# A change to a kernel

A Trainium2 kernel in Tile for eight cores. Each change is traced through the code before it is run; then its result is given, and at the end why.

## The inputs

From the reference program:

~~~python
D_MODEL = 1024
BATCH = 1
SEQ = 512
DEPTH = 2
HEAD_DIM = 64
SWA_HEADS = 6
SWA_KV_HEADS = 2
SWA_GROUP = SWA_HEADS // SWA_KV_HEADS
SWA_WINDOW = 128
DIL_WINDOWS = (128, 512, 2048)
DIL_RATES = (1, 4, 16)
DIL_GROUPS = 3
DIL_HEADS_PER_GROUP = 2
DIL_HEADS = DIL_GROUPS * DIL_HEADS_PER_GROUP
MEM_HEADS = 4
MEM_LEN = 256
N_BUCKETS = 32
MAX_DISTANCE = 2048
SELF_HEADS = SWA_HEADS + DIL_HEADS
FFN_DIM = 2816
BLOCK = 128
N_BRANCH = 3
N_SANDWICH = 6
EPS = 1e-6
A_Q = SWA_HEADS * HEAD_DIM
A_KV = SWA_KV_HEADS * HEAD_DIM
B_W = DIL_HEADS * HEAD_DIM
C_W = MEM_HEADS * HEAD_DIM
P_IN = A_Q + 2 * A_KV + 3 * B_W + C_W
kernel_name = "hybrid_swa_dilated_memory_macaron_block"
_drawn_inputs = setup_float32
def setup_float32(seed: int = 0) -> dict:
    key = jax.random.key(0)
    ks = jax.random.split(key, 20)
    f32 = jnp.float32
    def nrm(k, shape, fan_in):
        return jax.random.normal(k, shape, f32) * (fan_in ** -0.5)
    return {
        "x": jax.random.normal(ks[0], (BATCH, SEQ, D_MODEL), f32),
        "mem": jax.random.normal(ks[1], (BATCH, MEM_LEN, D_MODEL), f32),
        "rel_bias": 0.5 * jax.random.normal(ks[2], (N_BUCKETS, SELF_HEADS), f32),
        "norm_gain": 1.0 + 0.05 * jax.random.normal(ks[3], (DEPTH, N_SANDWICH, D_MODEL), f32),
        "mem_norm_gain": 1.0 + 0.05 * jax.random.normal(ks[4], (DEPTH, D_MODEL), f32),
        "w_ffn1_in": nrm(ks[5], (DEPTH, D_MODEL, 2 * FFN_DIM), D_MODEL),
        "w_ffn1_out": nrm(ks[6], (DEPTH, FFN_DIM, D_MODEL), FFN_DIM),
        "w_in": nrm(ks[7], (DEPTH, D_MODEL, P_IN), D_MODEL),
        "sinks": 0.5 * jax.random.normal(ks[8], (DEPTH, SWA_HEADS), f32),
        "w_mem_kv": nrm(ks[9], (DEPTH, D_MODEL, 2 * C_W), D_MODEL),
        "w_gate": nrm(ks[10], (DEPTH, D_MODEL, N_BRANCH * D_MODEL), D_MODEL),
        "b_gate": 0.01 * jax.random.normal(ks[11], (DEPTH, N_BRANCH, D_MODEL), f32),
        "w_br_a": nrm(ks[12], (DEPTH, A_Q, D_MODEL), A_Q),
        "w_br_b": nrm(ks[13], (DEPTH, B_W, D_MODEL), B_W),
        "w_br_c": nrm(ks[14], (DEPTH, C_W, D_MODEL), C_W),
        "w_o": nrm(ks[15], (DEPTH, D_MODEL, D_MODEL), D_MODEL),
        "w_ffn2_in": nrm(ks[16], (DEPTH, D_MODEL, 2 * FFN_DIM), D_MODEL),
        "w_ffn2_out": nrm(ks[17], (DEPTH, FFN_DIM, D_MODEL), FFN_DIM),
    }
def setup_float32(seed=0):
    import zlib
    import numpy as np
    out = dict(_drawn_inputs(seed))
    spreads = {}
    factors = {'sinks': 5.46, 'b_gate': 8.0}
    for name, (base, spread) in spreads.items():
        noise = np.random.default_rng([zlib.crc32(name.encode()), seed]).standard_normal(out[name].shape)
        drawn = base * np.exp(spread * noise) if base else spread * noise
        out[name] = __import__('jax').numpy.asarray(drawn.astype(out[name].dtype))
    for name, factor in factors.items():
        out[name] = (out[name] * factor).astype(out[name].dtype)
    return out
def setup_inputs():
    return {k: jnp.asarray(v).astype(jnp.bfloat16) for k, v in setup_float32(0).items()}
~~~

## The kernel

This version passes the check below. Parts that the changes do not touch are left out, as marked.

~~~python
import numpy as np
from contextlib import ExitStack
from concourse import mybir, bass
BF = mybir.dt.bfloat16
F32 = mybir.dt.float32
ALU = mybir.AluOpType
ACT = mybir.ActivationFunctionType
AX = mybir.AxisListType
EPS = 1e-6
NEG = -1e30
RG = [list(range(8))]
H = 352
MT = [(0, 128), (128, 128), (256, 96)]
DEPTH = 2
TOP, LEN = 511, 1024
def input_shard_spec():
    A = ("core_a", "core_b", "hbm")
    return {
        "w_ffn1_out": (None, A, None),
        "w_ffn2_out": (None, A, None),
        "w_gate": (None, None, A),
# ... lines 22 to 27 stand in the diff
    large = max_exact + (np.log(d / np.float32(max_exact)) / np.float32(np.log(2048 / max_exact))
                         * np.float32(16)).astype(np.int32)
    large = np.minimum(large, 31)
    return np.where(dist < max_exact, dist, large)
def _onehot(valid):
    oh = np.zeros((33, LEN), np.float32)
    for u in range(LEN):
# ... lines 35 to 40 left out
def _consts():
# ... lines 42 to 48 left out
    ], axis=1).astype(bf)
    idx = np.arange(128)
    ident = np.eye(128, dtype=np.float32)
    flip = np.zeros((128, 128), np.float32)
# ... lines 53 to 56 left out
    return oh, np.concatenate([ident, flip, perm], axis=1).astype(bf), pair
def kernel(tc, ins, outs):
    nc = tc.nc
    out = outs[0]
    oh_np, id_np, pair_np = _consts()
    oh_d = nc.inline_tensor(oh_np, name="c_onehot")
    id_d = nc.inline_tensor(id_np, name="c_ident")
# ... lines 64 to 69 stand in the diff
        wp = es.enter_context(tc.sbuf_pool(name="wts", bufs=1))
        fw = es.enter_context(tc.sbuf_pool(name="ffnw", bufs=2))
        xp = es.enter_context(tc.sbuf_pool(name="xchg", bufs=1))
        wk = es.enter_context(tc.sbuf_pool(name="work", bufs=1))
        pp = es.enter_context(tc.psum_pool(name="mm", bufs=3))
        pt = es.enter_context(tc.psum_pool(name="tp", bufs=1))
        def mmt(h, shape=(128, 512), dt=F32):
            return pp.tile(list(shape), dt, name=f"mm{h}", tag=f"mm{h}")
        def tpt(h, shape, dt=BF):
            return pt.tile(list(shape), dt, name=f"tp{h}", tag=f"tp{h}")
        def wt(h, name, shape, dt, bufs=1):
            return wk.tile(list(shape), dt, name=f"{name}{h}", tag=f"{name}{h}", bufs=bufs)
        x, xbs = [], []
        for h in range(2):
            xb = wt(h, "xb", (128, 256), BF)
            src = ins["x"][0, bass.ds(pid * 32 + 256 * h, 32), :].rearrange("t (f c) -> (t f) c", f=4)
# ... lines 86 to 89 left out
        ident, flip, perm = idf[:, 0:128], idf[:, 128:256], idf[:, 256:384]
# ... lines 91 to 99 left out
        def pace(inst, n=1):
            for _ in range(n):
                if pending:
                    d = pending.pop(0)()
                    tc.add_manual_dep(d.ins, inst.ins.name, DEP, reason="pace weight loads")
        def queue_load(o, i):
            pending.append(lambda: nc.sync.dma_start(out=o, in_=i))
        def load_ffn(l, which):
            win, wout = ins[f"w_ffn{which}_in"], ins[f"w_ffn{which}_out"]
            wi = fw.tile([128, 8, 2, H], BF, name="wi", tag="wi")
            src = win[l].rearrange("(k p) (two n) -> p k two n", p=128, two=2)
            for k in range(8):
                queue_load(wi[:, k], src[:, k, :, bass.ds(pid * H, H)])
            wo = fw.tile([128, 3, 1024], BF, name="wo", tag="wo")
            for m, (o, n) in enumerate(MT):
# ... lines 115 to 130 stand in the diff
                queue_load(br[64 * hh:64 * hh + 64, 0:3, :],
                           ins["w_br_a"][l, 192 * hh:192 * hh + 192, :].rearrange("(i d) n -> d i n", d=64))
            b = ins["w_br_b"][l].rearrange("(k p) n -> p k n", p=128)
            for k in range(3):
                queue_load(br[:, 3 + k, :], b[:, k])
            b = ins["w_br_c"][l].rearrange("(k p) n -> p k n", p=128)
            for k in range(2):
                queue_load(br[:, 6 + k, :], b[:, k])
            o = wp.tile([128, 8, 1024], BF, name="w_o", tag="w_o")
            src = ins["w_o"][l].rearrange("(k p) n -> p k n", p=128)
            for k in range(8):
                queue_load(o[:, k], src[:, k])
            return br, o
        ffn_w = load_ffn(0, 1)
# ... lines 145 to 148 left out
        ones128 = cp.tile([128, 128], BF, name="ones128")
# ... lines 150 to 152 left out
        Qbs = []
# ... lines 154 to 167 left out
        def rstd_of(src, eps, h):
            junk = wt(h, "junk", (128, 256), BF)
            ss = wt(h, "ss", (128, 1), F32)
            nc.scalar.activation(junk[:], src, ACT.Square, accum_out=ss[:])
            p = tpt(h, (128, 1), F32)
            nc.tensor.matmul(p[:], lhsT=pairm[:], rhs=ss[:], start=True, stop=True)
            v = wt(h, "var", (128, 1), F32)
            nc.vector.tensor_scalar_add(v[:], p[:], eps)
# ... lines 176 to 183 stand in the diff
            for j in range(2):
                nc.tensor.transpose(tp[:, j, :], xn[:, 128 * j:128 * j + 128], ident)
            hT = wt(h, "hT", (128, 8, 32), BF)
            c0 = (l * 6 + i) * 8
            nc.vector.tensor_tensor(
                out=hT[:].rearrange("p (f j) t -> p j f t", f=4),
                in0=tp[:].rearrange("p j (f t) -> p j f t", f=4),
# ... lines 191 to 203 stand in the diff
                inc = 0
                for (dst, src, kind, pat) in pairs:
                    inc += cc.remote_dma_broadcast_einops(dst, src, remote_sem=s, sizes={"j": 8} if "(j p)" in pat else None, **{kind: pat})
                cc.wait_inc(s, inc, acquire=[p[0] for p in pairs])
        def gather_h(hT, h):
# ... lines 209 to 219 stand in the diff
                    last = nc.tensor.matmul(dst[0:n], lhsT=wi[:, k, two, o:o + n], rhs=hg[:, :, k, :],
                                            start=(k == 0), stop=(k == 7), skip_group_check=True)
                pace(last)
            def glu(pa, pb, n, m0, nm):
                t = wt(h, "glu", (128, 512), F32)
                w = 256 * nm
                nc.scalar.activation(t[0:n, 0:w], pa[0:n, 0:w], ACT.Tanh, scale=0.5)
                nc.vector.scalar_tensor_tensor(out=t[0:n, 0:w], in0=t[0:n, 0:w], scalar=1.0, in1=pa[0:n, 0:w],
                                               op0=ALU.add, op1=ALU.mult)
                nc.vector.tensor_tensor(out=hid[0:n, m0:m0 + nm, :].rearrange("p m t -> p (m t)"), in0=t[0:n, 0:w],
                                        in1=pb[0:n, 0:w], op=ALU.mult)
            pa, pb = mmt(h), mmt(h)
# ... lines 232 to 245 stand in the diff
                    o, n = MT[m]
                    for s in range(2):
                        c = 32 * (2 * s2 + s)
                        for f in range(4):
                            last = nc.tensor.matmul(po[32 * f:32 * f + 32, s, :], lhsT=hid[0:n, m, c:c + 32],
                                                    rhs=wo[0:n, m, 256 * f:256 * f + 256], start=(m == 0 and s == 0), stop=(m == 2),
                                                    tile_position=(0, 32 * f), skip_group_check=True)
                return last
            def done(po, s2):
                if s2 % 2:
                    nc.vector.tensor_copy(part[:, 2 * s2:2 * s2 + 2, :], po[:])
                else:
                    nc.scalar.copy(part[:, 2 * s2:2 * s2 + 2, :], po[:])
# ... lines 259 to 279 stand in the diff
            nc.vector.memset(relb[32:33, :], NEG)
            nc.sync.dma_start(out=relb[0:32, :], in_=ins["rel_bias"][:, :])
            scr = wp.tile([128, 8192], BF, name="scr", tag="w_br")
            nc.sync.dma_start(out=scr[0:33, 0:4 * LEN], in_=oh_d[:, :])
            for ty, (h0, h1) in enumerate(((0, 6), (6, 8), (8, 10), (10, 12))):
                n = h1 - h0
                vs = wt(ty % 2, "glu", (6, LEN), BF)
                for c in range(0, LEN, 512):
                    pv = mmt(1)
                    nc.tensor.matmul(pv[0:n, :], lhsT=relb[:, h0:h1], rhs=scr[0:33, ty * LEN + c:ty * LEN + c + 512],
                                     start=True, stop=True)
                    nc.vector.tensor_copy(vs[0:n, c:c + 512], pv[0:n, :])
                nc.sync.dma_start(out=vec_d[h0:h1, :], in_=vs[0:n, :])
            for h in range(2):
                nk = 256 * (h + 1)
                b = cp.tile([128, 3, nk], BF, name=f"bias{h}")
                for i in range(3):
                    for part_, (h0, hs) in enumerate(((i, 3), (6 + 2 * i, 1))):
                        for a in range(2):
                            base = vec_d[h0 + hs * a, bass.ds(TOP - 31 - 256 * h - pid * 32, nk)]
# ... lines 300 to 312 stand in the diff
            scr = wp.tile([128, 8192], BF, name="scr2", tag="w_o")
            memT = scr[:, 0:2048].rearrange("p (k m) -> p k m", k=8)
            mkv = scr[:, 2048:3072].rearrange("p (k n) -> p k n", k=8)
            nc.sync.dma_start(out=mkv, in_=ins["w_mem_kv"][0].rearrange("(k p) n -> p k n", p=128))
            for mt in range(2):
                mb = scr[:, 3072 + 1024 * mt:4096 + 1024 * mt]
                mn = scr[:, 5120 + 1024 * mt:6144 + 1024 * mt]
                nc.sync.dma_start(out=mb, in_=ins["mem"][0, 128 * mt:128 * mt + 128, :])
                ss = wt(mt, "mss", (128, 1), F32)
                nc.scalar.activation(mn, mb, ACT.Square, accum_out=ss[:])
                r = wt(mt, "mr", (128, 1), F32)
                nc.vector.tensor_scalar(out=r[:], in0=ss[:], scalar1=1.0 / 1024, scalar2=EPS, op0=ALU.mult, op1=ALU.add)
# ... lines 325 to 340 left out
            for l in range(2):
                vc = cp.tile([128, 2, 256], BF, name=f"vc{l}")
# ... lines 343 to 348 left out
        gB = cp.tile([128, 2, 3, 256], BF, name="gB")
# ... lines 350 to 352 left out
        def prep_small():
            ng = ins["norm_gain"]
            for l in range(2):
                for f in range(4):
                    v = ng[l, :, 256 * f:256 * f + 256].rearrange("(i two) c -> two i c", two=2)[1]
                    nc.scalar.dma_start(out=gB[32 * f:32 * f + 32, l, :, :], in_=v.partition_broadcast(32))
            for l in range(2):
                nc.sync.dma_start(out=brow[3 * l:3 * l + 3, :],
                                  in_=ins["b_gate"][l].rearrange("i (k p) -> (i k) p", p=128)[bass.ds(pid * 3, 3), :])
            snk = cp.tile([64, 6], BF, name="snk")
            for l in range(2):
                for hh in range(2):
                    nc.sync.dma_start(out=snk[32 * hh:32 * hh + 32, 3 * l:3 * l + 3],
                                      in_=ins["sinks"][l, 3 * hh:3 * hh + 3].partition_broadcast(32))
            nc.vector.tensor_scalar_mul(nsink[:], snk[:], -1.0)
# ... lines 368 to 411 stand in the diff
                gp = mmt(h, (128, 256))
# ... lines 413 to 446 stand in the diff
                        last = nc.tensor.matmul(od[64 * hh:64 * hh + 64, 32 * pr:32 * pr + 32], lhsT=v_of(t)[:, 64 * hh:64 * hh + 64],
                                                rhs=PT[:, t, c0 + 32 * hh:c0 + 32 * hh + 32], start=(t == 0), stop=(t == nt - 1),
                                                tile_position=(0, 64 * hh), skip_group_check=True)
                return last
            def dens(dcol, cols):
                for hh in range(2):
                    for n_, c in enumerate(cols[hh]):
                        last = nc.tensor.matmul(od[64 * hh:64 * hh + 64, 256 + 32 * dcol:288 + 32 * dcol], lhsT=ones[:], rhs=c,
# ... lines 455 to 485 stand in the diff
            nc.vector.tensor_reduce(mj[64:128, :], negm[64:128, 0:3], axis=AX.X, op=ALU.min)
# ... lines 487 to 492 stand in the diff
            nc.scalar.activation(ek[0:64, :], ek[0:64, :], ACT.Exp)
            Ds = wt(h, "Ds", (128, 3, 64), BF)
            for i in range(3):
# ... lines 496 to 529 stand in the diff
            acc = wt(h, "glu", (128, 2, 256), F32)
            for b, (k0, k1) in enumerate(((0, 3), (3, 6), (6, 8))):
                bp = mmt(h, (128, 256))
                for t in range(8):
# ... lines 534 to 610 stand in the diff
            exchange([(xg[:], xo[:], "repeat", "R p c -> S p R c")], h)
            o = out[0, 256 * h:256 * h + 256, :].rearrange("(r t) c -> t r c", r=8)
# ... lines 613 to 615 stand in the diff
~~~

## The check

Each version is built for the chip and then run in the instruction-level simulator with its race detector on. The run must end, and the outputs must be finite and agree with the reference within bounds. A version can fail by a data race, a semaphore race, a deadlock, NaN or inf, wrong values, a read of memory that it has not written, or a refusal by the build. The simulator fills memory that was never written with NaN and refuses most reads of bytes that still belong to an earlier tile. Tile gives a tile its slot at its first write; tiles of one tag take their slots in the order in which the code first writes them, while other ready work may be reordered; a deadlock over slots is found when the kernel is built. The race detector takes semaphore waits and drains, with what follows from them, as order. Queue order serves between TensorE's matmuls and transposes, except in the row-tile case below; on another engine it does not order a compute instruction's write after an earlier compute instruction's read, whatever the distance. It also counts as data races, when nothing orders them, two engines on one PSUM bank and 32-partition quadrant, reads included; two matmuls from different row tiles of one tiling mode into one bank and quadrant; and two Pool instructions in which different Q7 cores both read or both write the same 16 partitions, the cores being counted from each operand's start partition. A wait on an engine's compute instruction covers its earlier compute instructions. Most reads of SBUF or PSUM bytes last written under another tensor's name are refused, padding included.

## Change 1, to the kernel above

~~~diff
--- before.py
+++ after.py
@@ -22,6 +22,11 @@
         "w_mem_kv": ("core_a", None, ("core_b", "hbm")),
         "mem_norm_gain": ("core_a", None),
     }
+def _take(g, n):
+    for _ in range(n):
+        if next(g, 1) is not None:
+            return
+        yield
 def _bucket(dist):
     max_exact = 16
     d = np.maximum(dist, 1).astype(np.float32)
@@ -64,6 +69,13 @@
     pr_d = nc.inline_tensor(pair_np, name="c_pair")
     vec_d = nc.dram_tensor("bias_vecs", [12, LEN], BF)
     pid = nc.sync.partition_id()
+    g3, g6 = (pid >= 3), (pid >= 6)
+    o_q1 = 128 * pid - 64 * ((pid >= 1) + (pid >= 2)) + 384 * g3 + 768 * g6
+    o_q2 = o_q1 + 192 - 128 * g3
+    o_kv = 128 * pid + 384 + 512 * (pid >= 1) - 896 * (pid >= 4) + 768 * (pid >= 5)
+    o_q1 = o_q1.with_bounds(min_val=0, max_val=1920)
+    o_q2 = o_q2.with_bounds(min_val=64, max_val=1984)
+    o_kv = o_kv.with_bounds(min_val=384, max_val=1664)
     DEP = mybir.DependencyInfo(mybir.DependencyClass.Sync, mybir.DependencyReason.DATA)
     with ExitStack() as es:
         cp = es.enter_context(tc.sbuf_pool(name="const", bufs=1))
@@ -115,16 +127,19 @@
                 queue_load(wo[0:n, m, :], wout[l, o:o + n, :])
             return wi, wo
         def load_in(l):
-            t = wp.tile([128, 8, 2048], BF, name="w_in", tag="w_in")
             src = ins["w_in"][l].rearrange("(k p) n -> p k n", p=128)
-            for k in range(8):
-                queue_load(t[:, k, 0:1024], src[:, k, 0:1024])
-                queue_load(t[:, k, 1024:2048], src[:, k, 1024:2048])
+            tq = wp.tile([128, 8, 2, 64], BF, name="w_q", tag="w_q", bufs=2)
+            tk = wp.tile([128, 8, 128], BF, name="w_kv", tag="w_kv", bufs=2)
+            for k in range(0, 8, 4):
+                queue_load(tk[:, k:k + 4], src[:, k:k + 4, bass.ds(o_kv, 128)])
+            for k in range(0, 8, 4):
+                for a, o in enumerate((o_q1, o_q2)):
+                    queue_load(tq[:, k:k + 4, a], src[:, k:k + 4, bass.ds(o, 64)])
             g = wp.tile([128, 8, 384], BF, name="w_g", tag="w_g", bufs=2)
             src = ins["w_gate"][l].rearrange("(k p) n -> p k n", p=128)
             for k in range(0, 8, 2):
                 queue_load(g[:, k:k + 2], src[:, k:k + 2])
-            return t, g
+            return tk, tq, g
         def load_out(l):
             br = wp.tile([128, 8, 1024], BF, name="w_br", tag="w_br")
             for hh in range(2):
@@ -176,8 +191,7 @@
             r = wt(h, "rstd", (128, 1), F32)
             nc.gpsimd.tensor_tensor(out=r[:], in0=v[:], in1=mhalf[:], op=ALU.pow)
             return r
-        def prenorm_T(l, i, h):
-            r = rstd_of(x[h][:], EPS, h)
+        def pre_T(r, l, i, h):
             xn = wt(h, "xn", (128, 256), BF)
             nc.vector.tensor_scalar_mul(xn[:], x[h][:], r[:])
             tp = tpt(h, (128, 2, 128))
@@ -191,13 +205,6 @@
                 in1=gT[:, c0:c0 + 8].rearrange("p (f j) -> p j f", f=4).unsqueeze(3).to_broadcast([128, 2, 4, 32]),
                 op=ALU.mult)
             return hT
-        def postnorm_add(y, l, ii, half, yscale, h):
-            r = rstd_of(y, EPS * yscale * yscale, h)
-            t = wt(h, "pn", (128, 256), F32)
-            nc.vector.scalar_tensor_tensor(out=t[:], in0=y, scalar=r[:], in1=gB[:, l, ii, :],
-                                           op0=ALU.mult, op1=ALU.mult)
-            nc.vector.scalar_tensor_tensor(out=x[h][:], in0=t[:], scalar=0.5 if half else 1.0, in1=x[h][:],
-                                           op0=ALU.mult, op1=ALU.add)
         def exchange(pairs, stream):
             with tc.collective(replica_groups=RG, shared_outs=[p[0] for p in pairs], sems=1, stream=stream) as cc:
                 (s,) = cc.sems
@@ -209,11 +216,10 @@
             hg = xp.tile([128, 8, 8, 32], BF, name=f"hg{h}", tag=f"hg{h}")
             exchange([(hg[:], hT[:], "repeat", "R p k t -> S p R k t")], h)
             return hg
-        def ffn_pre(l, which, h):
-            return gather_h(prenorm_T(l, 0 if which == 1 else 4, h), h)
-        def ffn_in(hg, wts, h):
+        def ffn_in(hg, wts, h, res):
             wi, wo = wts
             hid = wt(h, "hid", (128, 3, 256), BF)
+            res["hid"] = hid
             def proj(dst, two, m):
                 o, n = MT[m]
                 for k in range(8):
@@ -232,14 +238,18 @@
             for two, p in ((0, pa), (1, pb)):
                 for m in range(2):
                     proj(p[:, 256 * m:256 * m + 256], two, m)
-            glu(pa, pb, 128, 0, 2)
+                    if (two, m) == (1, 1):
+                        glu(pa, pb, 128, 0, 2)
+                    yield
             pa2, pb2 = mmt(h, (128, 256)), mmt(h, (128, 256))
             proj(pa2, 0, 2)
+            yield
             proj(pb2, 1, 2)
             glu(pa2, pb2, 96, 2, 1)
-            return hid
-        def ffn_out(hid, wts, h):
+            yield
+        def ffn_out(res, wts, h):
             wi, wo = wts
+            hid = res["hid"]
             part = xp.tile([128, 8, 256], BF, name=f"part{h}", tag=f"part{h}")
             def mms(po, s2, ms):
                 for m in ms:
@@ -259,21 +269,43 @@
             pos = [mmt(h, (128, 2, 256)) for _ in range(2)]
             for s2 in range(2):
                 mms(pos[s2], s2, (0, 1))
+                yield
             for s2 in range(2):
                 pace(mms(pos[s2], s2, (2,)))
                 done(pos[s2], s2)
+            yield
             for s2 in (2, 3):
                 po = mmt(h, (128, 2, 256))
                 pace(mms(po, s2, (0, 1, 2)))
                 done(po, s2)
+                if s2 == 2:
+                    yield
             recv = xp.tile([128, 8, 256], BF, name=f"recv{h}", tag=f"recv{h}")
             exchange([(recv[:], part[:], "rearrange", "R p S c -> S p R c")], h)
-            return recv
-        def ffn_post(recv, l, which, h):
+            res["recv"] = recv
+            yield
+        def norms(y, l, ii, half, yscale, nxt, h, res):
+            r = rstd_of(y, EPS * yscale * yscale, h)
+            yield
+            t = wt(h, "pn", (128, 256), F32)
+            nc.vector.scalar_tensor_tensor(out=t[:], in0=y, scalar=r[:], in1=gB[:, l, ii, :],
+                                           op0=ALU.mult, op1=ALU.mult)
+            nc.vector.scalar_tensor_tensor(out=x[h][:], in0=t[:], scalar=0.5 if half else 1.0, in1=x[h][:],
+                                           op0=ALU.mult, op1=ALU.add)
+            if nxt is None:
+                return
+            ln, i = nxt
+            r = rstd_of(x[h][:], EPS, h)
+            yield
+            res["hg"] = gather_h(pre_T(r, ln, i, h), h)
+            yield
+        def ffn_post(res, l, which, h, nxt):
+            recv = res["recv"]
             y = mmt(h, (128, 256))
             for r in range(8):
                 nc.tensor.matmul(y[:], lhsT=ident, rhs=recv[:, r, :], start=(r == 0), stop=(r == 7))
-            postnorm_add(y[:], l, 0 if which == 1 else 2, True, 2.0, h)
+            yield
+            yield from norms(y[:], l, 0 if which == 1 else 2, True, 2.0, nxt, h, res)
         bias = []
         def prep_bias():
             relb = cp.tile([33, 12], BF, name="relb")
@@ -300,13 +332,7 @@
                             src = bass.AP(base.tensor, base.offset, [[1, 32], [1, nk]])
                             o0 = 64 * part_ + 32 * a
                             nc.sync.dma_start(out=b[o0:o0 + 32, i, :], in_=src)
-                bp = cp.tile([128, 3, nk], BF, name=f"biasp{h}")
-                for i in range(3):
-                    for a in range(h + 1):
-                        nc.gpsimd.tensor_copy(
-                            out=bp[:, i, 256 * a:256 * a + 256].rearrange("p (b r t) -> p b r t", b=2, r=8),
-                            in_=b[:, i, 256 * a:256 * a + 256].rearrange("p (r b t) -> p b r t", r=8, b=2))
-                bias.append((b, bp))
+                bias.append(b)
         memkv = cp.tile([128, 8, 256], BF, name="memkv")
         vcs = []
         def prep_mem():
@@ -368,44 +394,30 @@
             bps = tpt(1, (128, 6))
             nc.tensor.transpose(bps[:], brow[:], ident[0:6, 0:6])
             nc.vector.tensor_scalar_mul(bT[:], bps[:], 0.5)
-        st = [dict(), dict()]
-        def mix_pre(l, h):
-            st[h]["hT"] = prenorm_T(l, 2, h)
-            st[h]["hg"] = gather_h(st[h]["hT"], h)
-        def mix_kv(l, h, w_in, n_pace):
-            s = st[h]
-            hT = s["hT"]
-            kvp = mmt(h, (128, 256))
-            for t, c in enumerate((384, 1024, 1152, 1280)):
-                for k in range(8):
-                    last = nc.tensor.matmul(kvp[:, 32 * t:32 * t + 32], lhsT=w_in[:, k, c:c + 128], rhs=hT[:, k, :],
-                                            start=(k == 0), stop=(k == 7), skip_group_check=True)
+        KV = xp.tile([128, 2, 8, 256], BF, name="KV")
+        Vt = xp.tile([128, 2, 2, 4, 128], BF, name="Vt")
+        def mix_kvq(s, h, w_kv, w_q):
+            hg = s["hg"]
+            kvp, qp = mmt(h, (128, 256)), mmt(h, (128, 256))
             for k in range(8):
-                for v, c in enumerate((512, 1408, 1536, 1664)):
-                    last = nc.tensor.matmul(kvp[32 * v:32 * v + 32, 128:256], lhsT=hT[:, k, :], rhs=w_in[:, k, c:c + 128],
-                                            start=(k == 0), stop=(k == 7), tile_position=(0, 32 * v), skip_group_check=True)
-            pace(last, n_pace)
+                last = nc.tensor.matmul(kvp[:], lhsT=w_kv[:, k, :], rhs=hg[:, :, k, :], start=(k == 0), stop=(k == 7))
+            pace(last)
             ks = wt(h, "ks", (128, 256), BF)
-            nc.vector.tensor_copy(ks[:], kvp[:])
-            exchange([(s["K"], ks[:, 0:128], "repeat", "R p c -> S p R c"),
-                      (s["V"], ks[:, 128:256], "repeat", "R (j p) c -> S (R p) j c")], h)
-            qp = mmt(h, (128, 8, 32))
-            for i in range(3):
-                for k in range(8):
-                    for hh in range(2):
-                        c = 192 * hh + 64 * i
-                        nc.tensor.matmul(qp[64 * hh:64 * hh + 64, i, :], lhsT=w_in[:, k, c:c + 64], rhs=hT[:, k, :],
-                                         start=(k == 0), stop=(k == 7), tile_position=(0, 64 * hh), skip_group_check=True)
-            for t, c in enumerate((640, 768, 896, 1792, 1920)):
-                for k in range(8):
-                    last = nc.tensor.matmul(qp[:, 3 + t, :], lhsT=w_in[:, k, c:c + 128], rhs=hT[:, k, :],
-                                            start=(k == 0), stop=(k == 7), skip_group_check=True)
-                if t % 2:
-                    pace(last, n_pace)
+            nc.scalar.copy(ks[:], kvp[:])
+            yield
+            for k in range(8):
+                last = nc.tensor.matmul(qp[:], lhsT=w_q[:, k].rearrange("p a c -> p (a c)"), rhs=hg[:, :, k, :],
+                                        start=(k == 0), stop=(k == 7))
+            pace(last)
+            qs = wt(h, "qs", (128, 8, 32), BF)
+            nc.vector.tensor_scalar_mul(qs[:].rearrange("p s t -> p (s t)"), qp[:], 0.125)
+            qr = xp.tile([128, 8, 32], BF, name=f"qr{h}", tag=f"qr{h}")
+            exchange([(KV[:, h], ks[:], "repeat", "R p c -> S p R c"),
+                      (qr[:], qs[:], "rearrange", "R p S t -> S p R t")], h)
             for hh in range(2):
-                nc.scalar.mul(out=Qbs[h][64 * hh:64 * hh + 64, :, hh, :], in_=qp[64 * hh:64 * hh + 64], mul=0.125)
-        def mix_gates(l, h, w_g, n_pace):
-            s = st[h]
+                nc.vector.tensor_copy(Qbs[h][64 * hh:64 * hh + 64, :, hh, :], qr[64 * hh:64 * hh + 64])
+            yield
+        def mix_gates(s, l, h, w_g):
             hg = s["hg"]
             gs = wt(h, "gs", (128, 8, 3, 32), BF)
             for j in range(3):
@@ -413,34 +425,34 @@
                 for k in range(8):
                     last = nc.tensor.matmul(gp[:], lhsT=w_g[:, k, 128 * j:128 * j + 128], rhs=hg[:, :, k, :],
                                             start=(k == 0), stop=(k == 7))
-                pace(last, n_pace)
+                pace(last)
                 t = wt(h, "glu", (128, 256), F32)
                 nc.scalar.activation(t[:], gp[:], ACT.Tanh, scale=0.5, bias=bT[:, 3 * l + j:3 * l + j + 1])
                 nc.vector.tensor_scalar(out=gs[:, :, j, :], in0=t[:].rearrange("p (r t) -> p r t", r=8), scalar1=0.5, scalar2=0.5,
                                         op0=ALU.mult, op1=ALU.add)
+                if j < 2:
+                    yield
             gr = xp.tile([128, 8, 96], BF, name=f"gr{h}", tag=f"gr{h}")
             exchange([(gr[:], gs[:].rearrange("p s j t -> p s (j t)"), "rearrange", "R p S c -> S p R c")], h)
             s["gr"] = gr
-        def attention(l, h, n_pace):
-            s = st[h]
+            yield
+        def attention(s, l, h):
             Qb = Qbs[h]
             nh = h + 1
             nk = 256 * nh
             q64 = [Qb[:, pr].rearrange("p a t -> p (a t)") for pr in range(8)]
-            Kg, Vg, Kp = st[0]["Kall"], st[0]["Vall"], st[0]["Kp"]
-            for kt in range(4):
-                nc.vector.tensor_copy(out=Kp[:, h, kt].rearrange("p b (r t) -> p b r t", r=8),
-                                      in_=Kg[:, h, :, kt, :].rearrange("p r (b t) -> p b r t", b=2))
             vc = vcs[l]
             negm = wt(h, "negm", (128, 4), BF)
-            sm = mmt(h, (128, 256))
-            for p_ in range(2):
-                nc.tensor.matmul(sm[64 * p_:64 * p_ + 64, :], lhsT=q64[6 + p_], rhs=memkv[:, 4 * l + p_, :],
-                                 start=True, stop=True, tile_position=(0, 64 * p_), skip_group_check=True)
-            nc.vector.tensor_reduce(negm[:, 3:4], sm[:], axis=AX.X, op=ALU.max, negate=True)
             D = wt(h, "D", (128, 4, 128), BF)
-            nc.vector.tensor_scalar_mul(D[:, 3, :], ident, negm[:, 3:4])
-            od = mmt(h)
+            PAIRS = [((i, 0), (3 + i, 1 + i)) for i in range(3)]
+            def scores(i):
+                sp = mmt(h, (128, nk))
+                nc.tensor.matmul(sp[:], lhsT=flip, rhs=bias[h][:, i, :], start=True, stop=False, skip_group_check=True)
+                for p_, (qi, kt) in enumerate(PAIRS[i]):
+                    last = nc.tensor.matmul(sp[64 * p_:64 * p_ + 64, :], lhsT=q64[qi], rhs=KV[:, 0:nh, kt, :],
+                                            start=False, stop=True, tile_position=(0, 64 * p_), skip_group_check=True)
+                nc.vector.tensor_reduce(negm[:, i:i + 1], sp[:], axis=AX.X, op=ALU.max, negate=True)
+                return last
             def pv(pr, v_of, PT, c0, nt):
                 for hh in range(2):
                     for t in range(nt):
@@ -455,31 +467,13 @@
                                                 start=(n_ == 0), stop=(n_ == len(cols[hh]) - 1),
                                                 tile_position=(0, 64 * hh), skip_group_check=True)
                 return last
-            stm = mmt(h, (128, 2, 128))
-            for t in range(2):
-                nc.tensor.matmul(stm[:, t, :], lhsT=ones128[:], rhs=D[:, 3, :], start=True, stop=False, skip_group_check=True)
-                for p_ in range(2):
-                    nc.tensor.matmul(stm[:, t, 64 * p_:64 * p_ + 64], lhsT=memkv[:, 4 * l + p_, 128 * t:128 * t + 128],
-                                     rhs=q64[6 + p_], start=False, stop=True, skip_group_check=True)
-            PTm = wt(h, "PTm", (128, 2, 128), BF)
-            nc.scalar.activation(PTm[:], stm[:], ACT.Exp)
+            for i in range(3):
+                pace(scores(i))
+                yield
+            sm = mmt(h, (128, 256))
             for p_ in range(2):
-                pv(6 + p_, lambda t: vc[:, t, 128 * p_:128 * p_ + 128], PTm, 64 * p_, 2)
-                dens(4 + p_, [[PTm[:, t, 64 * p_ + 32 * hh:64 * p_ + 32 * hh + 32] for t in range(2)] for hh in range(2)])
-            rd = wt(h, "rd", (128, 6, 32), F32)
-            oT = wt(h, "oT", (128, 8, 32), BF)
-            o3 = od[:, 0:256].rearrange("p (a t) -> p a t", a=8)
-            d3 = od[:, 256:448].rearrange("p (a t) -> p a t", a=6)
-            def rcp(a0, a1):
-                nc.vector.reciprocal(rd[:, a0:a1], d3[:, a0:a1])
-            for i in range(3):
-                sp = mmt(h, (128, nk))
-                nc.tensor.matmul(sp[:], lhsT=flip, rhs=bias[h][0][:, i, :], start=True, stop=False, skip_group_check=True)
-                for p_, (qi, kt) in enumerate(((i, 0), (3 + i, 1 + i))):
-                    nc.tensor.matmul(sp[64 * p_:64 * p_ + 64, :], lhsT=q64[qi],
-                                     rhs=Kg[:, 0:nh, :, kt, :].rearrange("p h r t -> p (h r) t"),
-                                     start=False, stop=True, tile_position=(0, 64 * p_), skip_group_check=True)
-                nc.vector.tensor_reduce(negm[:, i:i + 1], sp[:], axis=AX.X, op=ALU.max, negate=True)
+                nc.tensor.matmul(sm[64 * p_:64 * p_ + 64, :], lhsT=q64[6 + p_], rhs=memkv[:, 4 * l + p_, :],
+                                 start=True, stop=True, tile_position=(0, 64 * p_), skip_group_check=True)
             nm = wt(h, "nm", (128, 3), BF)
             nc.vector.tensor_tensor(out=nm[0:64, :], in0=negm[0:64, 0:3], in1=nsink[:, 3 * l:3 * l + 3], op=ALU.min)
             mj = wt(h, "mj", (128, 1), BF)
@@ -487,6 +481,14 @@
             nc.vector.tensor_copy(nm[64:128, :], mj[64:128, :].to_broadcast([64, 3]))
             for i in range(3):
                 nc.vector.tensor_scalar_mul(D[:, i, :], ident, nm[:, i:i + 1])
+            nc.vector.tensor_reduce(negm[:, 3:4], sm[:], axis=AX.X, op=ALU.max, negate=True)
+            nc.vector.tensor_scalar_mul(D[:, 3, :], ident, negm[:, 3:4])
+            vps = tpt(h, (128, 8, 128))
+            for t2 in range(2):
+                for v in range(4):
+                    nc.tensor.transpose(vps[:, 4 * t2 + v, :], KV[:, h, 4 + v, 128 * t2:128 * t2 + 128], ident)
+            nc.scalar.copy(Vt[:, h].rearrange("p a v c -> p (a v c)"), vps[:].rearrange("p v c -> p (v c)"))
+            yield
             ek = wt(h, "ek", (128, 3), F32)
             nc.gpsimd.memset(ek[64:128, :], 0.0)
             nc.vector.tensor_tensor(out=ek[0:64, :], in0=nm[0:64, :], in1=nsink[:, 3 * l:3 * l + 3], op=ALU.subtract)
@@ -496,34 +498,66 @@
                 nc.vector.tensor_scalar_mul(Ds[:, i, :], ident[:, 0:64], ek[:, i:i + 1])
             nt = 2 * nh
             PTs = []
-            for i in range(3):
+            def transposed(i):
                 sT = mmt(h, (128, nt, 128))
-                bv = bias[h][1][:, i, :].rearrange("p (t k) -> p t k", k=128)
                 for t in range(nt):
-                    hk, t2 = t // 2, t % 2
-                    nc.tensor.matmul(sT[:, t, :], lhsT=bv[:, t, :], rhs=flip, start=True, stop=False, skip_group_check=True)
-                    nc.tensor.matmul(sT[:, t, :], lhsT=ones128[:], rhs=D[:, i, :], start=False, stop=False, skip_group_check=True)
-                    for p_, (qi, kt) in enumerate(((i, 0), (3 + i, 1 + i))):
-                        last = nc.tensor.matmul(sT[:, t, 64 * p_:64 * p_ + 64], lhsT=Kp[:, hk, kt, t2, :],
-                                                rhs=q64[qi], start=False, stop=True, skip_group_check=True)
-                pace(last, n_pace)
+                    nc.tensor.matmul(sT[:, t, :], lhsT=bias[h][:, i, 128 * t:128 * t + 128], rhs=flip, start=True, stop=False,
+                                     skip_group_check=True)
+                    for p_, (qi, kt) in enumerate(PAIRS[i]):
+                        nc.tensor.matmul(sT[:, t, 64 * p_:64 * p_ + 64], lhsT=KV[:, t // 2, kt, 128 * (t % 2):128 * (t % 2) + 128],
+                                         rhs=q64[qi], start=False, stop=False, skip_group_check=True)
+                    last = nc.tensor.matmul(sT[:, t, :], lhsT=ones128[:], rhs=D[:, i, :], start=False, stop=True, skip_group_check=True)
+                pace(last)
                 PT = wt(h, "PT", (128, 4, 128), BF, bufs=3)
                 nc.scalar.activation(PT[:, 0:nt, :], sT[:], ACT.Exp)
                 PTs.append(PT)
-                pv(i, lambda t: Vg[:, t // 2, t % 2, :], PT, 0, nt)
-                pv(3 + i, lambda t: Vg[:, t // 2, 2 * (1 + i) + t % 2, :], PT, 64, nt)
+            def weighted(i):
+                PT = PTs[i]
+                pv(i, lambda t: Vt[:, t // 2, t % 2, 0, :], PT, 0, nt)
+                pv(3 + i, lambda t: Vt[:, t // 2, t % 2, 1 + i, :], PT, 64, nt)
                 last = dens(i, [[Ds[:, i, 32 * hh:32 * hh + 32]] + [PT[:, t, 32 * hh:32 * hh + 32] for t in range(nt)] for hh in range(2)])
-                pace(last, n_pace)
+                pace(last)
+            def rcp(a0, a1):
+                nc.vector.reciprocal(rd[:, a0:a1], d3[:, a0:a1])
+            rd = wt(h, "rd", (128, 6, 32), F32)
+            oT = wt(h, "oT", (128, 8, 32), BF)
+            transposed(0)
+            yield
+            transposed(1)
+            yield
+            od = mmt(h)
+            o3 = od[:, 0:256].rearrange("p (a t) -> p a t", a=8)
+            d3 = od[:, 256:448].rearrange("p (a t) -> p a t", a=6)
+            weighted(0)
+            yield
+            transposed(2)
+            yield
+            weighted(1)
+            yield
+            stm = mmt(h, (128, 2, 128))
+            for t in range(2):
+                nc.tensor.matmul(stm[:, t, :], lhsT=ones128[:], rhs=D[:, 3, :], start=True, stop=False, skip_group_check=True)
+                for p_ in range(2):
+                    nc.tensor.matmul(stm[:, t, 64 * p_:64 * p_ + 64], lhsT=memkv[:, 4 * l + p_, 128 * t:128 * t + 128],
+                                     rhs=q64[6 + p_], start=False, stop=True, skip_group_check=True)
+            PTm = wt(h, "PTm", (128, 2, 128), BF)
+            nc.scalar.activation(PTm[:], stm[:], ACT.Exp)
+            yield
+            weighted(2)
+            dens(3, [[P_[:, t, 64 + 32 * hh:96 + 32 * hh] for P_ in PTs for t in range(nt)] for hh in range(2)])
+            yield
+            for p_ in range(2):
+                pv(6 + p_, lambda t: vc[:, t, 128 * p_:128 * p_ + 128], PTm, 64 * p_, 2)
+                dens(4 + p_, [[PTm[:, t, 64 * p_ + 32 * hh:64 * p_ + 32 * hh + 32] for t in range(2)] for hh in range(2)])
+            rcp(0, 3)
+            rcp(3, 4)
             rcp(4, 6)
-            rcp(0, 3)
-            dens(3, [[P_[:, t, 64 + 32 * hh:96 + 32 * hh] for P_ in PTs for t in range(nt)] for hh in range(2)])
-            rcp(3, 4)
-            nc.vector.tensor_tensor(out=oT[:, 6:8], in0=o3[:, 6:8], in1=rd[:, 4:6], op=ALU.mult)
             nc.vector.tensor_tensor(out=oT[:, 0:3], in0=o3[:, 0:3], in1=rd[:, 0:3], op=ALU.mult)
             nc.vector.tensor_tensor(out=oT[:, 3:6], in0=o3[:, 3:6], in1=rd[:, 3:4].to_broadcast([128, 3, 32]), op=ALU.mult)
+            nc.vector.tensor_tensor(out=oT[:, 6:8], in0=o3[:, 6:8], in1=rd[:, 4:6], op=ALU.mult)
             s["oT"] = oT
-        def mix_merge(l, h, wts, n_pace):
-            s = st[h]
+            yield
+        def mix_merge(s, l, h, wts):
             br, wo = wts
             oT, gr = s["oT"], s["gr"]
             g = gr[:].rearrange("p r c -> p (r c)")
@@ -534,77 +568,39 @@
                     for k in range(k0, k1):
                         last = nc.tensor.matmul(bp[:, 32 * t:32 * t + 32], lhsT=br[:, k, 128 * t:128 * t + 128], rhs=oT[:, k, :],
                                                 start=(k == k0), stop=(k == k1 - 1), skip_group_check=True)
-                pace(last, n_pace)
+                pace(last)
                 nc.vector.tensor_tensor(out=acc[:, min(b, 1), :], in0=g[:, 256 * b:256 * b + 256], in1=bp[:], op=ALU.mult)
                 if b == 1:
                     nc.vector.tensor_tensor(out=acc[:, 0, :], in0=acc[:, 0, :], in1=acc[:, 1, :], op=ALU.add)
+                if b < 2:
+                    yield
             mg = wt(h, "mg", (128, 256), BF)
             nc.vector.tensor_tensor(out=mg[:], in0=acc[:, 0, :], in1=acc[:, 1, :], op=ALU.add)
+            yield
             y = mmt(h, (128, 256))
             for k in range(8):
                 for f in range(4):
                     last = nc.tensor.matmul(y[32 * f:32 * f + 32, :], lhsT=mg[:, 32 * k:32 * k + 32], rhs=wo[:, k, 256 * f:256 * f + 256],
                                             start=(k == 0), stop=(k == 7), tile_position=(0, 32 * f), skip_group_check=True)
-            pace(last, n_pace)
-            postnorm_add(y[:], l, 1, False, 1.0, h)
-        Kall = xp.tile([128, 2, 8, 4, 32], BF, name="Kall")
-        Vall = xp.tile([128, 2, 8, 128], BF, name="Vall")
-        for h in range(2):
-            st[h]["K"] = Kall[:, h].rearrange("p r k t -> p r (k t)")
-            st[h]["V"] = Vall[:, h]
-        Kp = xp.tile([128, 2, 4, 2, 128], BF, name="Kp")
-        st[0]["Kall"], st[0]["Vall"], st[0]["Kp"] = Kall, Vall, Kp
+            pace(last)
+            yield
+            yield from norms(y[:], l, 1, False, 1.0, (l, 4), h, s)
+        def step(g, n=1):
+            for _ in range(n):
+                if next(g, 1) is not None:
+                    return
+        def drain(*gs):
+            for g in gs:
+                for _ in g:
+                    pass
+        def weave(pattern, **gs):
+            for c in pattern:
+                next(gs[c], None)
+            drain(*gs.values())
         def flush(left=0):
             while len(pending) > left:
                 pending.pop(0)()
-        hgA = ffn_pre(0, 1, 0)
-        hgB = ffn_pre(0, 1, 1)
-        for l in range(DEPTH):
-            if l == 0:
-                w_in, w_g = load_in(0)
-            hidA = ffn_in(hgA, ffn_w, 0)
-            recvA = ffn_out(hidA, ffn_w, 0)
-            if l == 0:
-                prep_small()
-                prep_mem()
-                prep_bias()
-            hidB = ffn_in(hgB, ffn_w, 1)
-            ffn_post(recvA, l, 1, 0)
-            mix_pre(l, 0)
-            recvB = ffn_out(hidB, ffn_w, 1)
-            if l == 0:
-                flush()
-            w_out = load_out(l)
-            ffn_w2 = load_ffn(l, 2)
-            mix_kv(l, 0, w_in, 2)
-            mix_gates(l, 0, w_g, 1)
-            ffn_post(recvB, l, 1, 1)
-            mix_pre(l, 1)
-            mix_kv(l, 1, w_in, 2)
-            flush(11)
-            attention(l, 0, 1)
-            mix_merge(l, 0, w_out, 1)
-            hgA = ffn_pre(l, 2, 0)
-            mix_gates(l, 1, w_g, 1)
-            attention(l, 1, 1)
-            mix_merge(l, 1, w_out, 1)
-            flush()
-            hgB = ffn_pre(l, 2, 1)
-            if l + 1 < DEPTH:
-                nxt = load_ffn(l + 1, 1)
-                w_in, w_g = load_in(l + 1)
-            hidA = ffn_in(hgA, ffn_w2, 0)
-            recvA = ffn_out(hidA, ffn_w2, 0)
-            hidB = ffn_in(hgB, ffn_w2, 1)
-            ffn_post(recvA, l, 2, 0)
-            if l + 1 < DEPTH:
-                hgA = ffn_pre(l + 1, 1, 0)
-            recvB = ffn_out(hidB, ffn_w2, 1)
-            ffn_post(recvB, l, 2, 1)
-            if l + 1 < DEPTH:
-                ffn_w = nxt
-                hgB = ffn_pre(l + 1, 1, 1)
-        for h in range(2):
+        def store(h):
             xo = wt(h, "xn", (128, 256), BF)
             nc.vector.tensor_copy(xo[:], x[h][:])
             xg = xp.tile([128, 8, 256], BF, name=f"recv{h}", tag=f"recv{h}")
@@ -613,3 +609,63 @@
             for f in range(4):
                 eng = nc.scalar if f % 2 else nc.sync
                 eng.dma_start(out=o[:, :, 256 * f:256 * f + 256], in_=xg[32 * f:32 * f + 32])
+        A, B = dict(), dict()
+        st = (A, B)
+        es.enter_context(tc.manual_schedule(engines={mybir.EngineType.PE}))
+        for h in range(2):
+            r = rstd_of(x[h][:], EPS, h)
+            st[h]["hg"] = gather_h(pre_T(r, 0, 0, h), h)
+        w_kv, w_q, w_g = load_in(0)
+        w_out = load_out(0)
+        postB = iter(())
+        for l in range(DEPTH):
+            weave("aabababbaa", a=ffn_in(A["hg"], ffn_w, 0, A), b=postB)
+            drain(ffn_out(A, ffn_w, 0))
+            fB = ffn_in(B["hg"], ffn_w, 1, B)
+            step(fB, 5)
+            pA = ffn_post(A, l, 1, 0, (l, 2))
+            step(pA); step(fB); step(pA)
+            oB = ffn_out(B, ffn_w, 1)
+            step(oB, 3); step(pA); drain(oB); drain(pA)
+            if l == 0:
+                prep_small()
+                prep_bias()
+                prep_mem()
+            flush()
+            ffn_w2 = load_ffn(l, 2)
+            pB = ffn_post(B, l, 1, 1, (l, 2))
+            weave("kkpgpgpgp", k=mix_kvq(A, 0, w_kv, w_q), p=pB, g=mix_gates(A, l, 0, w_g))
+            aA = attention(A, l, 0)
+            kB = mix_kvq(B, 1, w_kv, w_q)
+            weave("aaaaaaakak", a=aA, k=kB)
+            gB_ = mix_gates(B, l, 1, w_g)
+            mA = mix_merge(A, l, 0, w_out)
+            weave("gmgmgmm", g=gB_, m=_take(mA, 4))
+            aB = attention(B, l, 1)
+            weave("aaamaaamaaam", a=_take(aB, 9), m=mA)
+            flush()
+            if l + 1 < DEPTH:
+                nxt = load_ffn(l + 1, 1)
+                w_kv, w_q, w_g = load_in(l + 1)
+            fA = ffn_in(A["hg"], ffn_w2, 0, A)
+            step(fA)
+            drain(aB)
+            mB = mix_merge(B, l, 1, w_out)
+            weave("fmfmmfmfmfm", f=fA, m=_take(mB, 6))
+            oA = ffn_out(A, ffn_w2, 0)
+            weave("oom", o=oA, m=mB)
+            if l + 1 < DEPTH:
+                w_out = load_out(l + 1)
+            fB = ffn_in(B["hg"], ffn_w2, 1, B)
+            last_l = l + 1 == DEPTH
+            pA = ffn_post(A, l, 2, 0, None if last_l else (l + 1, 0))
+            step(fB, 5); step(pA); step(fB); step(pA)
+            oB = ffn_out(B, ffn_w2, 1)
+            step(oB, 3); step(pA); drain(oB); drain(pA)
+            postB = ffn_post(B, l, 2, 1, None if last_l else (l + 1, 0))
+            if last_l:
+                store(0)
+                drain(postB)
+                store(1)
+            else:
+                ffn_w = nxt
~~~

### Trace

1. Hunks in order.
 - `_take`: a helper that takes n steps of a generator.
 - Offsets `o_q1`, `o_q2`, `o_kv` from `pid`.
 - `load_in`: one `w_in` tile becomes `w_kv` and `w_q` (bufs=2).
 - `prenorm_T`/`postnorm_add` become `pre_T` and `norms`.
 - `ffn_in`, `ffn_out`, `ffn_post` become generators.
 - `prep_bias` loses `biasp`.
 - `mix_kvq` computes a 128-column slab per core and exchanges into `KV` and `qr`.
 - `mix_gates`, `attention` and `mix_merge` become generators; `Vt` comes from PE transposes through tag `tp{h}`.
 - The main loop is rewritten with `weave`, `step`, `drain`, with PE under `manual_schedule`. `load_out(0)` moves ahead of the loop.

2. Are the offsets right?
 - `o_q1` for pid 0..7: 0, 64, 128, 640, 768, 896, 1792, 1920.
 - `o_q2`: 192, 256, 320, 704, 832, 960, 1856, 1984.
 - `o_kv`: 384, 1024, 1152, 1280, 512, 1408, 1536, 1664.
 
 These are the columns of the removed code in the same order (four K slabs, then four V slabs), and all lie inside the bounds given.

3. Does the layout after `mix_kvq` agree with its readers? `rhs=hg[:, :, k, :]` has columns in (R, t) order, which is the natural token order of the half. `KV[:, h]` gets slab R at index R, and `qr[p, R, t]` holds query slab R for this core's tokens. `Qbs[h][64*hh.., :, hh, :]` takes the matching half. The keys are in natural order, so `bias[h][:, i, 128*t:...]` without the removed permutation matches. `vps[:, 4*t2+v, :]` is slab 4+v transposed, which is how `Vt[:, t//2, t%2, v, :]` is read. The values line up.

4. PSUM slots. Tags `mm0` and `mm1` have three banks each, `tp0` and `tp1` one each: eight. `vps` is 8*128*2 = 2048 bytes, one bank. In `attention` the order is sp0, sp1, sp2, sm, sT0, sT1, od, sT2, stm. Each fourth tile finds a bank whose reduce or Exp is already traced; `od` holds one while sT2 and stm take the others. The weaves pair generators of different h, or `mix_kvq` and `mix_gates` of one h, whose tiles are evacuated before the next yield. No bank starves here.

5. Accumulation. In `transposed`, `start=True` for column block t clears the bits of the bank. The Trainium skill's PSUM page says that only bits, not data, are cleared. Block t's group is finished (`ones128`, `stop=True`) before block t+1 starts, so no partial sum is lost. `od` groups also finish one by one within their partitions.

6. Generator counts. `ffn_in` yields six times, so `step(fB, 5)` plus one `step(fB)` runs all of it, and `res["hid"]` exists before `ffn_out` reads it. `_take(mA, 4)` stops after the projection into y; `norms` runs in the next weave. `A["hg"]` and `B["hg"]` are set before each call that reads them.

7. Tags of the moved weight load. `load_out` makes `br = wp.tile(..., tag="w_br")` and `o = wp.tile(..., tag="w_o")`, in pool `wts` with bufs=1. `prep_bias` makes `scr = wp.tile([128, 8192], BF, name="scr", tag="w_br")`, and `prep_mem` makes `scr2` with `tag="w_o"`. Formerly, `prep_mem` and `prep_bias` ran before `w_out = load_out(l)`, so scratch was written first and given up before the weights. Now `w_out = load_out(0)` stands before the loop and the preps run after `drain(oB)`. The loads are only queued, so the question is whether any is issued before the preps; slots go by first write.

8. Pops before the preps. `pace` pops one entry per call.
 - `ffn_in` A: six `proj`, six pops.
 - `ffn_out` A: s2 = 0, 1 in the second loop, then s2 = 2, 3: four pops.
 - `ffn_in` B: six.
 - `ffn_out` B: four.
 
 Total: 20, all before `prep_small()`, since oB is drained first.

9. Queue contents. `load_in(0)` adds 2 (`tk`) + 4 (`tq`) + 4 (`g`) = 10. `load_out(0)` adds 2 + 3 + 2 = 7 on `br`, then 8 on `o`. Lines 145 to 148, after `load_ffn(0, 1)`, are left out. However, the first `proj` reads `wi[:, k]` for all eight k before its own `pace`, so the eight `wi` loads must already have been issued; at most the three `wo` loads can remain queued. The queue ahead of `br` is therefore 10 to 13 entries, and 20 pops issue at least seven `br` loads. With 10 ahead, they also issue three `w_o` loads. All of `br` is written before `prep_bias` runs.

10. Consequence. `br` owns the single `w_br` slot by its first write. Its readers are the matmuls of `mix_merge` (`lhsT=br[:, k, ...]`), traced far later. `scr`, the second tile of the tag, is first written by `nc.sync.dma_start(out=scr[0:33, 0:4 * LEN], in_=oh_d[:, :])`, and that write must await the release of `br`. Can `mix_merge` run without it? It reads `oT`, which depends on `scores`, which reads `bias[h]`, loaded from `vec_d`, which comes from matmuls on `scr`. So `scr` waits for `br`, and `br`'s readers wait for `scr`. PE's fixed order adds the same edge, as the `relb` matmuls stand ahead of `mix_merge`'s.

11. Could reordering escape it? Tiles of one tag are first written in code order, so `scr` cannot go ahead of `br`, and no other slot exists with bufs=1. With 10 entries ahead, `o` and `scr2` on `w_o` close a like cycle through `memkv`.

12. Other places, briefly. `load_out(1)` follows the drained `mB`, so its slots come free. `w_q`, `w_kv` and `w_g` have two slots for two layers. `store` reuses tag `recv{h}` after its readers.

13. Weighing. The offsets, layouts and PSUM use hold up. The `w_br` cycle follows from printed counts on every schedule, whatever the omitted lines do with the three `wo` loads. The forecast is a deadlock over slots found when the kernel is built, before any value is computed.

Verdict before the run: it deadlocks (chance of passing: 4 in 100).

### Result

The version deadlocked.

~~~text
concourse.bass_interp.DeadlockException: Deadlock detected!
Tile ek0_2691 (needed by I-2692, InstMemset from kernel.py::493) is waiting for a slot of tag 'ek0' (without tag= or offset=, a tile's tag is its name) of pool 'work' (bufs=1); all of that tag's slots are held by ek0_949.
Tile ek1_3051 (needed by I-3052, InstMemset from kernel.py::493) is waiting for a slot of tag 'ek1' (without tag= or offset=, a tile's tag is its name) of pool 'work' (bufs=1); all of that tag's slots are held by ek1_1309.
Tile scr_650 (needed by I-651, InstDMACopy from kernel.py::315) is waiting for a slot of tag 'w_br' of pool 'wts' (bufs=1); all of that tag's slots are held by w_br_222.
Tile scr2_710 (needed by I-711, InstDMACopy from kernel.py::342) is waiting for a slot of tag 'w_o' of pool 'wts' (bufs=1); all of that tag's slots are held by w_o_223.
If the tiles on a line above must be live at the same time, raise bufs= for their tag or give some of them another tag.
Core 0, ins I-654, InstMatmult from kernel.py::321 deadlocked waiting for instruction I-651, InstDMACopy from kernel.py::315 to complete in instruction I-654
Core 0, ins I-655, InstTensorCopy from kernel.py::323 deadlocked waiting for instruction I-654, InstMatmult from kernel.py::321 to complete in instruction I-655
Core 0, ins I-657, InstMatmult from kernel.py::321 deadlocked waiting for instruction I-651, InstDMACopy from kernel.py::315 to complete in instruction I-657
Core 0, ins I-657, InstMatmult from kernel.py::321 deadlocked waiting for instruction I-654, InstMatmult from kernel.py::321 to start in instruction I-657
Core 0, ins I-658, InstTensorCopy from kernel.py::323 deadlocked waiting for instruction I-657, InstMatmult from kernel.py::321 to complete in instruction I-658
Core 0, ins I-659, InstDMACopy from kernel.py::324 deadlocked waiting for instruction I-655, InstTensorCopy from kernel.py::323 to complete in instruction I-659
[cut]
~~~

## Trying a fix

Steps 7 to 11 found it: `scr_650` waits on `w_br_222`, `scr2_710` on `w_o_223`; the `ek` lines follow from the stall. Here `load_out(0)` is moved behind both scratches. The same misplacement makes `norms` read `gB` before `prep_small()` writes it, so that call moves ahead of `ffn_post`.

~~~diff
--- before.py
+++ after.py
@@ -617,9 +617,10 @@
             st[h]["hg"] = gather_h(pre_T(r, 0, 0, h), h)
         w_kv, w_q, w_g = load_in(0)
-        w_out = load_out(0)
         postB = iter(())
         for l in range(DEPTH):
             weave("aabababbaa", a=ffn_in(A["hg"], ffn_w, 0, A), b=postB)
             drain(ffn_out(A, ffn_w, 0))
+            if l == 0:
+                prep_small()
             fB = ffn_in(B["hg"], ffn_w, 1, B)
             step(fB, 5)
@@ -629,7 +630,7 @@
             step(oB, 3); step(pA); drain(oB); drain(pA)
             if l == 0:
-                prep_small()
                 prep_bias()
                 prep_mem()
+                w_out = load_out(0)
             flush()
             ffn_w2 = load_ffn(l, 2)
~~~

Both scratch tiles are written and last read before `br` and `o` take their slots, and `flush()` then issues all 15 output-weight loads before `mix_merge`. The 20 earlier pops need only drain 10 to 13 entries. `gB` is written before its first read. The remaining risk is a value fault or race elsewhere in the rewritten schedule that the deadlock hid. Chance of passing: 74 in 100.

The patched version passed the check.

The run confirms that the deadlock is gone and that the check finds no further fault; the patched version was not run on a chip. The patch cures the slot cycle. It gives up queueing the first layer's output weights before the first FFNs, so no `pace` there can issue them. No run tested the `prep_small()` hunk alone, and the message did not show a `gB` fault. That part rests on the printed lines, with 350 to 352 left out.

## Why change 1 failed

The deciding rule is stated with the check: within one tag, tiles get their slots at first write in code order. With `bufs=1` the later tile also needs every accessor of the earlier one to be done. Before the change, `load_out(l)` came after both preps, so scratch was first.

`gB` follows another rule: a read traced before the write cannot wait for it. Its fault does not come from the same misplacement as the slot cycle, as the text on the fix has it: it comes from `prep_small()` being moved later, wherever `load_out(0)` stands. `prep_small()` formerly preceded the first `ffn_post`.

On a chip. The build stops while the instructions are being ordered, so no program exists and nothing reaches a chip.

The trace in hindsight. The forecast of a deadlock was right. Steps 7 to 10 decided it, and their counts hold: the 20 pops, and the 10 and 7 loads against 10 to 13 entries ahead.

Step 9 had to bound the queue because the lines after `ffn_w = load_ffn(0, 1)` are left out; its bound was enough for `w_br`. Step 11 left the `w_o` cycle conditional, and the message settles it: `w_o_223` holds the slot, so fewer than 13 entries stood ahead of the `br` loads.

The trace followed the moved preps only for their slots. It did not ask what they write: in the first layer, `norms` reads `gB` in the third `step(pA)`, ahead of `prep_small()`. The build stopped on the slots, so the result did not show this. The patched version keeps the offsets, layouts and the order of PSUM tiles inside `attention`, and it passes, which agrees with steps 2 to 6.

To carry over. When a weight load that is queued and issued piecemeal is moved ahead of code using scratch under the same single-slot tag, count the pops to see which tile is written first. Then check whether that tile's readers depend on the scratch. When preparation code moves later, also check that nothing now reads what it writes before it runs.
